# A change to a kernel

A Trainium2 kernel in Tile. Each change is traced through the code before it is run; then its result is given, and at the end why.

## The inputs

From the reference program:

~~~python
D_MODEL = 1024
BATCH = 1
SEQ = 2048
DEPTH = 1
GLA_HEADS = 4
GLA_DK = 64
GLA_DV = 128
GLA_QK_WIDTH = GLA_HEADS * GLA_DK
GLA_WIDTH = GLA_HEADS * GLA_DV
GATE_RANK = 16
GATE_NORMALIZER = 16.0
CHUNK = 64
CONV_WIDTH = D_MODEL // 2
CONV_GROUPS = 8
CONV_K = 3
MIX_WIDTH = GLA_WIDTH + CONV_WIDTH
D_FF = int(math.ceil(8 * D_MODEL / 3 / 256) * 256)
NORM_EPS = 1e-6
COL_Q = GLA_QK_WIDTH
COL_K = GLA_QK_WIDTH
COL_V = GLA_WIDTH
COL_G = GLA_WIDTH
COL_A = GATE_RANK
COL_CB = CONV_WIDTH
COL_CC = CONV_WIDTH
COL_CH = CONV_WIDTH
IN_COLS = COL_Q + COL_K + COL_V + COL_G + COL_A + COL_CB + COL_CC + COL_CH
kernel_name = "hymba_gla_shortconv_block"
_drawn_inputs = setup_inputs
def setup_inputs(seed: int = 0) -> dict:
    key = jax.random.key(seed)
    ks = jax.random.split(key, 16)
    f32 = jnp.float32
    n = lambda k, shape, scale: (jax.random.normal(k, shape, f32) * scale)
    return {
        "x": n(ks[0], (BATCH, SEQ, D_MODEL), 1.0),
        "norm1_g": 1.0 + n(ks[1], (DEPTH, D_MODEL), 0.02),
        "w_in": n(ks[2], (DEPTH, D_MODEL, IN_COLS), D_MODEL ** -0.5),
        "w_gate_up": n(ks[3], (DEPTH, GATE_RANK, GLA_QK_WIDTH), GATE_RANK ** -0.5),
        "b_gate": n(ks[4], (DEPTH, GLA_QK_WIDTH), 0.01),
        "gla_norm_g": 1.0 + n(ks[5], (DEPTH, GLA_DV), 0.02),
        "conv_w": n(ks[6], (DEPTH, CONV_K, CONV_WIDTH), CONV_K ** -0.5),
        "w_out": n(ks[7], (DEPTH, MIX_WIDTH, D_MODEL), MIX_WIDTH ** -0.5),
        "norm2_g": 1.0 + n(ks[8], (DEPTH, D_MODEL), 0.02),
        "w_ffn_gate": n(ks[9], (DEPTH, D_MODEL, D_FF), D_MODEL ** -0.5),
        "w_ffn_up": n(ks[10], (DEPTH, D_MODEL, D_FF), D_MODEL ** -0.5),
        "w_ffn_down": n(ks[11], (DEPTH, D_FF, D_MODEL), D_FF ** -0.5),
        "norm_f_g": 1.0 + n(ks[12], (D_MODEL,), 0.02),
    }
def setup_inputs(seed=0):
    import zlib
    import numpy as np
    out = dict(_drawn_inputs(seed))
    spreads = {}
    factors = {'b_gate': 8.0, 'gla_norm_g': 6.834, 'norm2_g': 4.98, 'norm_f_g': 2.887}
    for name, (base, spread) in spreads.items():
        noise = np.random.default_rng([zlib.crc32(name.encode()), seed]).standard_normal(out[name].shape)
        drawn = base * np.exp(spread * noise) if base else spread * noise
        out[name] = __import__('jax').numpy.asarray(drawn.astype(out[name].dtype))
    for name, factor in factors.items():
        out[name] = (out[name] * factor).astype(out[name].dtype)
    return out
~~~

## The kernel

This version passes the check below.

~~~python
from itertools import chain
import concourse.bass as bass
import concourse.tile as tile
from concourse import mybir
from concourse._compat import with_exitstack
from concourse.masks import make_identity
F32 = mybir.dt.float32
F32R = mybir.dt.float32r
U32 = mybir.dt.uint32
AF = mybir.ActivationFunctionType
ALU = mybir.AluOpType
PSUM = bass.MemoryType.PSUM
DRAM = bass.MemoryType.DRAM
P = 128
D = 1024
SEQ = 2048
PB = 512
NB = SEQ // PB
KD = D // P
PT = PB // P
HEADS = 4
DFF = 2816
NF = DFF // P
EPS = 1e-6
PRODUCTS = [
    ("A11", "B11"), ("S1", "T1"), ("A12", "B21"), ("S2", "T2"),
    ("S3", "T3"), ("A22", "T4"), ("S4", "B22"),
]
WIDE = (0, 1, 2, 3, 4, 6)
C_G1, C_G2, C_GF, C_BG, C_GN, C_CW = 0, 8, 16, 24, 26, 27
N_SMALL = 39
@with_exitstack
def tile_hymba_block(ctx, tc, x, xt, win, wa, wgu, wout, wffn, wdown, small, out):
    nc = tc.nc
    act, dve, pool, pe = nc.scalar, nc.vector, nc.gpsimd, nc.tensor
    def pool_of(name, bufs, **kw):
        return ctx.enter_context(tc.tile_pool(name=name, bufs=bufs, **kw))
    const = pool_of("const", 1)
    opp = pool_of("opp", 28)
    rawp = pool_of("rawp", 2)
    wqp = pool_of("wqp", 5)
    tp = pool_of("tp", 10)
    bx = pool_of("bx", 8)
    tiny = pool_of("tiny", 2)
    ps = pool_of("ps", 8, space=PSUM)
    dram = pool_of("dram", 1, space=DRAM)
    ident = const.tile([P, P], F32, name="ident")
    make_identity(nc, ident)
    ones = const.tile([P, P], F32, name="ones")
    dve.memset(ones[:], 1.0)
    mask = const.tile([P, 2, P], F32, name="mask")
    dve.memset(mask[:], 1.0)
    pool.affine_select(
        out=mask[:], in_=mask[:], compare_op=ALU.is_ge, fill=0.0, base=0,
        pattern=[[0, 2], [1, P]], channel_multiplier=-1,
    )
    one_t = ones[:, 0:1]
    sml = const.tile([P, N_SMALL], F32, name="sml")
    nc.sync.dma_start(sml[:], small)
    wgu_sb = const.tile([P, 256], F32, name="wgu_sb")
    wa_sb = const.tile([P, KD, 32], F32, name="wa_sb")
    scores = const.tile([P, HEADS, P], F32, name="scores")
    dve.memset(scores[:], 0.0)
    carry = const.tile([P, HEADS, P], F32, name="carry")
    dve.memset(carry[:], 0.0)
    state = [const.tile([P, P], F32, name=f"state{i}") for i in range(2)]
    halo = const.tile([P, 4, 2], F32, name="halo")
    dve.memset(halo[:], 0.0)
    def scratch(name, n):
        return [
            [dram.tile([P, PB], F32, name=f"{name}{b}_{i}") for i in range(n)] for b in range(NB)
        ]
    s_kq, s_d, s_v, s_g = scratch("sk", 4), scratch("sd", 2), scratch("sv", 4), scratch("sg", 4)
    s_mix, s_x1, s_act = scratch("sm", 4), scratch("sx", KD), scratch("sa", NF)
    s_gla = [dram.tile([P, HEADS, PB], F32, name=f"sgla{b}") for b in range(NB)]
    s_rb = [dram.tile([P, PB], F32, name=f"srb{b}") for b in range(NB)]
    def col(c):
        return sml[:, c : c + 1]
    def bank(name="mm"):
        return ps.tile([P, PB], F32, name=name, tag="mm")
    def tt(name):
        return tp.tile([P, PB], F32, name=name, tag="t")
    def bt(name, shape=(P, PB)):
        return bx.tile(list(shape), F32, name=name, tag="b")
    def load(dst, src):
        nc.sync.dma_start(dst, src)
    def store(dst, src):
        nc.scalar.dma_start(dst, src)
    def split(src, hi, lo):
        act.activation(hi, src, AF.Copy)
        dve.tensor_tensor(lo, src, hi.bitcast(F32), ALU.subtract)
    def rsqrt(y, v, l, y0):
        act.activation(l, v, AF.Ln)
        act.activation(y0, l, AF.Exp, scale=-0.5)
        dve.tensor_tensor(l, y0, y0, ALU.mult)
        dve.scalar_tensor_tensor(l, l, -0.5, v, ALU.mult, ALU.mult)
        dve.scalar_tensor_tensor(y, l, 1.5, y0, ALU.add, ALU.mult)
    def column_rstd(ssq, n):
        tot = bank("tot")
        pe.matmul(tot[:], ones[:], ssq[:], start=True, stop=True)
        v, l, y0 = bt("v"), bt("l"), bt("y0")
        dve.tensor_scalar(v[:], tot[:], 1.0 / n, EPS, ALU.mult, ALU.add)
        rsqrt(v[:], v[:], l[:], y0[:])
        return v
    background = []
    pace = [0]
    def step():
        while background:
            try:
                next(background[0])
                return
            except StopIteration:
                background.pop(0)
    def tick():
        pace[0] += 1
        if pace[0] % 2 == 0:
            step()
    def drain_background(until=lambda: False):
        while background and not until():
            step()
    def split_op(src):
        o = opp.tile([P, 2, PB], F32R, name="op", tag="op")
        split(src, o[:, 0, :], o[:, 1, :])
        return o
    def build(quad):
        ops = {b: [] for _, b in PRODUCTS}
        for k in range(4):
            def put(n, src):
                ops[n].append(split_op(src[:]))
            b11 = quad(k, 0)
            put("B11", b11)
            b12 = quad(k, 1)
            t1 = bt("t1")
            pool.tensor_tensor(t1[:], b12[:], b11[:], ALU.subtract)
            put("T1", t1)
            b21 = quad(k + 4, 0)
            put("B21", b21)
            b22 = quad(k + 4, 1)
            pool.tensor_tensor(t1[:], b22[:], t1[:], ALU.subtract)
            put("T2", t1)
            pool.tensor_tensor(b12[:], b22[:], b12[:], ALU.subtract)
            put("T3", b12)
            pool.tensor_tensor(t1[:], t1[:], b21[:], ALU.subtract)
            put("T4", t1)
            put("B22", b22)
        return ops
    def weight_quarter(src):
        h = wqp.tile([P, 2, PB], F32R, name="wq", tag="wq")
        split(src, h[:, 0, :], h[:, 1, :])
        return h
    def unit_weights(src):
        raw = rawp.tile([P, 4, PB], F32, name="raw", tag="raw")
        load(raw[:], src)
        a11, a12, a22, a21 = [raw[:, i, :] for i in range(4)]
        s1 = rawp.tile([P, PB], F32, name="s1", tag="s1", bufs=1)[:]
        w = {"A11": weight_quarter(a11)}
        pool.tensor_tensor(s1, a21, a22, ALU.add)
        w["S1"] = weight_quarter(s1)
        w["A12"] = weight_quarter(a12)
        pool.tensor_tensor(a21, a11, a21, ALU.subtract)
        pool.tensor_tensor(a11, s1, a11, ALU.subtract)
        w["S2"] = weight_quarter(a11)
        w["S3"] = weight_quarter(a21)
        w["A22"] = weight_quarter(a22)
        pool.tensor_tensor(a12, a12, a11, ALU.subtract)
        w["S4"] = weight_quarter(a12)
        return w
    def product_step(o, w, op, k, first):
        c = slice(k * P, (k + 1) * P)
        wh, wl = w[:, 0, c], w[:, 1, c]
        xh, xl = op[k][:, 0, :], op[k][:, 1, :]
        pe.matmul(o[:], wh, xh, start=first and k == 0, stop=False, skip_group_check=True)
        pe.matmul(o[:], wh, xl, start=False, stop=False, skip_group_check=True)
        pe.matmul(o[:], wl, xh, start=False, stop=k == 3, skip_group_check=True)
    def unit(src, ops, wide=()):
        w = unit_weights(src)
        o = [None] * 7
        def mul(i, bank_of=None):
            if i in wide:
                return
            o[i] = bank() if bank_of is None else o[bank_of]
            n, m = PRODUCTS[i]
            for k in range(4):
                product_step(o[i], w[n], ops[m], k, bank_of is None)
            tick()
        for i in wide:
            o[i] = bank()
        for k in range(4 if wide else 0):
            for i in wide:
                n, m = PRODUCTS[i]
                product_step(o[i], w[n], ops[m], k, True)
        mul(0)
        p1 = tt("p1")
        act.activation(p1[:], o[0][:], AF.Copy)
        mul(1)
        if wide:
            mul(2)
            c11 = tt("c11")
            dve.tensor_tensor(c11[:], o[2][:], p1[:], ALU.add)
        else:
            mul(2, 0)
            c11 = o[0]
        mul(3)
        u2 = tt("u2")
        dve.tensor_tensor(u2[:], o[3][:], p1[:], ALU.add)
        if wide:
            mul(4)
            dve.tensor_tensor(p1[:], u2[:], o[4][:], ALU.add)
        else:
            mul(4, 3)
            dve.tensor_tensor(p1[:], o[3][:], p1[:], ALU.add)
        c22 = tt("c22")
        dve.tensor_tensor(c22[:], o[1][:], p1[:], ALU.add)
        mul(5)
        dve.tensor_tensor(p1[:], p1[:], o[5][:], ALU.subtract)
        if wide:
            dve.tensor_tensor(u2[:], u2[:], o[1][:], ALU.add)
            mul(6)
        else:
            mul(6, 1)
        dve.tensor_tensor(u2[:], u2[:], o[6 if wide else 1][:], ALU.add)
        return [(0, 0, c11, not wide), (1, 1, c22, False), (1, 0, p1, False), (0, 1, u2, False)]
    def settled(c, in_psum):
        if not in_psum:
            return c
        s = tt("c11")
        act.activation(s[:], c[:], AF.Copy)
        return s
    def silu(c, in_psum):
        s = tt("sg") if in_psum else c
        act.activation(s[:], c[:], AF.Silu)
        return s
    rbs = {}
    def row_stats(b):
        ssq = tiny.tile([P, PT, 2], F32, name="ssq", tag="ssq")
        for t in range(PT):
            for e in range(2):
                xn = bt("xn")
                r0 = b * PB + t * P
                load(xn[:], x[r0 : r0 + P, e * PB : (e + 1) * PB])
                act.activation(xn[:], xn[:], AF.Square, accum_out=ssq[:, t, e : e + 1])
            yield
        v, l, y0 = [tiny.tile([P, PT], F32, name=n, tag=n) for n in ("msq", "rl", "ry")]
        dve.tensor_tensor(v[:], ssq[:, :, 0], ssq[:, :, 1], ALU.add)
        dve.tensor_scalar(v[:], v[:], 1.0 / D, EPS, ALU.mult, ALU.add)
        rsqrt(v[:], v[:], l[:], y0[:])
        rb_ps = bank("rb_ps")
        for t in range(PT):
            rep = tiny.tile([P, P], F32, name="rep", tag="rep")
            dve.tensor_copy(rep[:], v[:, t : t + 1].to_broadcast([P, P]))
            pe.transpose(rb_ps[:, t * P : (t + 1) * P], rep[:], ident[:])
        rb = tiny.tile([P, PB], F32, name="rb2", tag="rb")
        act.activation(rb[:], rb_ps[:], AF.Copy)
        if b < 2:
            rbs[b] = rb
        else:
            store(s_rb[b][:], rb[:])
    def scaled(src, g, rb):
        h = bt("h")
        load(h[:], src)
        dve.scalar_tensor_tensor(h[:], h[:], g, rb[:], ALU.mult, ALU.mult)
        return h
    def build_h(half):
        a = [bank("a_ps") for _ in range(2)]
        for j in range(2):
            b = 2 * half + j
            if b not in rbs:
                rbs[b] = tiny.tile([P, PB], F32, name="rb2", tag="rb")
                load(rbs[b][:], s_rb[b][:])
        def quad(k, j):
            h = scaled(xt[2 * half + j, :, k, :], col(C_G1 + k), rbs[2 * half + j])
            p0 = 32 * (k % 4)
            pe.matmul(
                a[j][p0 : p0 + 32, :], wa_sb[:, k, :], h[:], start=k < 4, stop=k >= 4,
                tile_position=(0, p0), skip_group_check=True,
            )
            return h
        ops = build(quad)
        a_sb = [bt("a_sb") for _ in range(2)]
        for j in range(2):
            act.activation(a_sb[j][:], a[j][:], AF.Copy)
            background.append(forget_gate(2 * half + j, a_sb[j]))
        return ops
    def forget_gate(b, a_sb):
        em, dn, el = [
            tiny.tile([P, 2, PT], F32, name=n, tag=n, bufs=4) for n in ("em", "dn", "el")
        ]
        for i in range(2):
            z = bank("z")
            pe.matmul(z[:], wgu_sb[:, i * P : (i + 1) * P], a_sb[:], start=True, stop=True)
            bg = col(C_BG + i)
            t1, t2 = bt("g1"), bt("g2")
            act.activation(t1[:], z[:], AF.Abs, bias=bg)
            dve.tensor_scalar(t2[:], z[:], bg, 0.0, ALU.add, ALU.min)
            act.activation(t1[:], t1[:], AF.Exp, scale=-1.0)
            act.activation(t1[:], t1[:], AF.Ln, bias=one_t)
            dve.tensor_tensor(t2[:], t2[:], t1[:], ALU.subtract)
            for t in range(PT):
                s = slice(t * P, (t + 1) * P)
                dve.tensor_tensor_scan(t1[:, s], ones[:], t2[:, s], 0.0, ALU.mult, ALU.add)
            bs = t1.rearrange("p (a b) -> p a b", b=P)
            dd = t2.rearrange("p (a b) -> p a b", b=P)
            act.activation(em[:, i, :], bs[:, :, 63], AF.Exp, scale=1.0 / 16.0)
            dve.tensor_tensor(dd, bs, bs[:, :, 63:64].to_broadcast([P, PT, P]), ALU.subtract)
            act.activation(el[:, i, :], dd[:, :, P - 1], AF.Exp, scale=1.0 / 16.0)
            dve.tensor_tensor(dn[:, i, :], em[:, i, :], el[:, i, :], ALU.mult)
            store(s_d[b][i][:], t2[:])
            yield
        decays[b] = em, dn, el
    def in_proj(half, ops):
        def units():
            for u in range(12):
                yield unit(win[u], ops, WIDE if u == 0 and half == 0 else ())
        units = units()
        for dst, i0 in ((s_kq, 0), (s_kq, 2), (s_v, 0), (s_v, 2)):
            for r, j, c, p in next(units):
                store(dst[2 * half + j][i0 + r][:], settled(c, p)[:])
        for i0 in (0, 2):
            for r, j, c, p in next(units):
                store(s_g[2 * half + j][i0 + r][:], silu(c, p)[:])
        background.append(gla_half(half))
        for i0 in (0, 2):
            cc = {(r, j): settled(c, p) for r, j, c, p in next(units)}
            ch = {(r, j): c for r, j, c, _ in next(units)}
            for r in range(2):
                i = i0 + r
                for j in range(2):
                    s = tp.tile([P, PB + 2], F32, name="u", tag="t")
                    dve.tensor_tensor(s[:, 2:], ch[r, j][:], cc[r, j][:], ALU.mult)
                    dve.tensor_copy(s[:, 0:2], halo[:, i, :])
                    dve.tensor_copy(halo[:, i, :], s[:, PB : PB + 2])
                    y = cc[r, j]
                    dve.tensor_scalar(y[:], s[:, 0:PB], col(C_CW + i), None, ALU.mult)
                    for n in (1, 2):
                        dve.scalar_tensor_tensor(
                            y[:], s[:, n : n + PB], col(C_CW + 4 * n + i), y[:], ALU.mult, ALU.add
                        )
            for r, j, c, _ in next(units):
                y = cc[r, j]
                dve.tensor_tensor(y[:], c[:], y[:], ALU.mult)
                store(s_mix[2 * half + j][i0 + r][:], y[:])
    def gla_half(half):
        chunks = [(b, t) for b in (2 * half, 2 * half + 1) for t in range(PT)]
        nxt = gla_load(*chunks[0])
        for n, (b, t) in enumerate(chunks):
            cur = nxt
            s = gla_scores(b, t, *cur)
            yield
            if n + 1 < len(chunks):
                nxt = gla_load(*chunks[n + 1])
            o = gla_outputs(b, t, *s)
            yield
            gla_finish(b, t, *o)
            done.add((b, t))
            yield
    decays = {}
    done = set()
    def gla_load(b, t):
        s = slice(t * P, (t + 1) * P)
        kq, dd, vt, g = (
            bt("kq", (P, 4, P)), bt("dd", (P, 2, P)), bt("vt", (P, 4, P)), bt("gt", (P, 4, P))
        )
        for dst, src in ((kq, s_kq), (dd, s_d), (vt, s_v), (g, s_g)):
            for i, r in enumerate(src[b]):
                load(dst[:, i, :], r[:, s])
        e = bt("ee", (P, 4, P))
        act.activation(e[:, 0:2, :], dd[:], AF.Exp, scale=-1.0 / 16.0)
        act.activation(e[:, 2:4, :], dd[:], AF.Exp, scale=1.0 / 16.0)
        dve.tensor_tensor(kq[:, 0:2, :], kq[:, 0:2, :], e[:, 0:2, :], ALU.mult)
        dve.scalar_tensor_tensor(
            kq[:, 2:4, :], kq[:, 2:4, :], 0.125, e[:, 2:4, :], ALU.mult, ALU.mult
        )
        return kq, vt, g
    def gla_scores(b, t, kq, vt, g):
        sc = [ps.tile([P, 2, P], F32, name="sc", tag="mm") for _ in range(2)]
        for i in range(2):
            for e in range(2):
                r = slice(64 * e, 64 * e + 64)
                pe.matmul(sc[e][:, i, :], kq[r, i, :], kq[r, 2 + i, :], start=True, stop=True)
        smv = scores.rearrange("p (i e) c -> p e i c", e=2)
        for e in range(2):
            dve.copy_predicated(smv[:, e], mask[:].bitcast(U32), sc[e][:])
        kt_ps = ps.tile([P, 2, P], F32, name="kt_ps", tag="mm")
        for i in range(2):
            pe.transpose(kt_ps[:, i, :], kq[:, i, :], ident[:])
        v_ps = ps.tile([P, HEADS, P], F32, name="v_ps", tag="mm")
        for h in range(HEADS):
            pe.transpose(v_ps[:, h, :], vt[:, h, :], ident[:])
        kt = bt("kt", (P, 2, P))
        act.activation(kt[:], kt_ps[:], AF.Copy)
        v = bt("v", (P, HEADS, P))
        act.activation(v[:], v_ps[:], AF.Copy)
        if b or t:
            em = decays[b][0]
            for h in range(HEADS):
                i, r = h // 2, slice(64 * (h % 2), 64 * (h % 2) + 64)
                act.activation(carry[r, h, :], state[i][r, :], AF.Copy, scale=em[r, i, t : t + 1])
        return kq, kt, v, g
    def gla_outputs(b, t, kq, kt, v, g):
        first = b == 0 and t == 0
        _, dn, el = decays[b]
        o = ps.tile([P, HEADS, P], F32, name="o_ps", tag="mm")
        for h in range(HEADS):
            pe.matmul(o[:, h, :], v[:, h, :], scores[:, h, :], start=True, stop=first)
            if not first:
                pe.matmul(o[:, h, :], carry[:, h, :], kq[:, 2 + h // 2, :], start=False, stop=True)
        if b < NB - 1 or t < PT - 1:
            kv = ps.tile([P, 2, P], F32, name="kv", tag="mm")
            for i in range(2):
                for e in range(2):
                    pe.matmul(
                        kv[64 * e : 64 * e + 64, i, :], kt[:, i, 64 * e : 64 * e + 64],
                        v[:, 2 * i + e, :], start=True, stop=True,
                    )
            for i in range(2):
                last = el[:, i, t : t + 1]
                if first:
                    dve.tensor_scalar(state[i][:], kv[:, i, :], last, None, ALU.mult)
                else:
                    kvs = tiny.tile([P, P], F32, name="kvs", tag="kvs")
                    dve.tensor_scalar(kvs[:], kv[:, i, :], last, None, ALU.mult)
                    dve.scalar_tensor_tensor(
                        state[i][:], state[i][:], dn[:, i, t : t + 1], kvs[:], ALU.mult, ALU.add
                    )
        o2 = o.rearrange("p h c -> p (h c)")
        osb, sq = bt("osb"), bt("sq")
        act.activation(osb[:], o2, AF.Copy)
        act.activation(sq[:], o2, AF.Square)
        return osb, sq, g
    def gla_finish(b, t, osb, sq, g):
        rs = column_rstd(sq, P)
        dve.scalar_tensor_tensor(osb[:], osb[:], col(C_GN), rs[:], ALU.mult, ALU.mult)
        ov = osb.rearrange("p (h c) -> p h c", c=P)
        dve.tensor_tensor(ov, ov, g[:], ALU.mult)
        store(s_gla[b][:, :, t * P : (t + 1) * P], ov)
    def plain_weights(src, n):
        raw = rawp.tile([P, 4, PB], F32, name="raw", tag="raw")
        load(raw[:, 0:n, :], src)
        for i in range(n):
            h = weight_quarter(raw[:, i, :])
            for k in range(4):
                yield h[:, 0, k * P : (k + 1) * P], h[:, 1, k * P : (k + 1) * P]
    def sum_squares(ssq, y, first):
        if first:
            act.activation(ssq[:], y[:], AF.Square)
        else:
            q = tt("q")
            act.activation(q[:], y[:], AF.Square)
            pool.tensor_tensor(ssq[:], ssq[:], q[:], ALU.add)
    def build_mix(half):
        ops = []
        for k in range(KD):
            pair = []
            for j in range(2):
                b = 2 * half + j
                m = bt("m")
                load(m[:], s_gla[b][:, k, :] if k < HEADS else s_mix[b][k - HEADS][:])
                pair.append(split_op(m[:]))
            ops.append(pair)
        return ops
    def rb_later(ssq, b):
        yield
        rb = column_rstd(ssq, D)
        store(s_rb[b][:], rb[:])
        yield
    def out_proj(half, ops):
        ssq = [tiny.tile([P, PB], F32, name=f"ssx{j}", tag=f"ssx{j}", bufs=1) for j in range(2)]
        ws = chain.from_iterable(plain_weights(wout[u], 4) for u in range(4))
        for d0 in range(0, KD, 2):
            o = {(e, j): bank() for e in range(2) for j in range(2)}
            for k in range(KD):
                for e in range(2):
                    wh, wl = next(ws)
                    for j in range(2):
                        m = ops[k][j]
                        pe.matmul(o[e, j][:], wh, m[:, 0, :], start=k == 0, stop=False)
                        pe.matmul(o[e, j][:], wh, m[:, 1, :], start=False, stop=False)
                    for j in range(2):
                        pe.matmul(
                            o[e, j][:], wl, ops[k][j][:, 0, :], start=False, stop=k == KD - 1
                        )
                tick()
            for e in range(2):
                for j in range(2):
                    b, dt = 2 * half + j, d0 + e
                    y = tt("y")
                    load(y[:], xt[b, :, dt, :])
                    dve.tensor_tensor(y[:], y[:], o[e, j][:], ALU.add)
                    store(s_x1[b][dt][:], y[:])
                    sum_squares(ssq[j], y, dt == 0)
        for j in range(2):
            background.append(rb_later(ssq[j], 2 * half + j))
    def build_h2(half):
        rb = []
        for j in range(2):
            r = tiny.tile([P, PB], F32, name="rb2", tag="rb")
            load(r[:], s_rb[2 * half + j][:])
            rb.append(r)
        return build(lambda k, j: scaled(s_x1[2 * half + j][k][:], col(C_G2 + k), rb[j]))
    def ffn_up(half, ops):
        for m in range(NF // 2):
            us = unit(wffn[2 * m], ops, range(7) if m == 0 else ())
            sg = {(r, j): silu(c, p) for r, j, c, p in us}
            for r, j, c, _ in unit(wffn[2 * m + 1], ops):
                s = sg[r, j]
                dve.tensor_tensor(s[:], c[:], s[:], ALU.mult)
                store(s_act[2 * half + j][2 * m + r][:], s[:])
    def build_act(b):
        ops = []
        for f in range(NF):
            a = bt("av")
            load(a[:], s_act[b][f][:])
            ops.append(split_op(a[:]))
        return ops
    def ffn_down(b, ops):
        ssq = tiny.tile([P, PB], F32, name="ssx0", tag="ssx0", bufs=1)
        ws = chain.from_iterable(plain_weights(wdown[u], 4) for u in range(11))
        ys = []
        for d0 in range(0, KD, 4):
            o = [bank() for _ in range(4)]
            for f in range(NF):
                for e in range(4):
                    wh, wl = next(ws)
                    pe.matmul(o[e][:], wh, ops[f][:, 0, :], start=f == 0, stop=False)
                    pe.matmul(o[e][:], wh, ops[f][:, 1, :], start=False, stop=False)
                    pe.matmul(o[e][:], wl, ops[f][:, 0, :], start=False, stop=f == NF - 1)
                tick()
            for e in range(4):
                y = tt("y")
                load(y[:], s_x1[b][d0 + e][:])
                dve.tensor_tensor(y[:], y[:], o[e][:], ALU.add)
                sum_squares(ssq, y, d0 + e == 0)
                ys.append(y)
        def finish():
            yield
            rb = column_rstd(ssq, D)
            for dt in range(KD):
                y = ys[dt]
                dve.scalar_tensor_tensor(y[:], y[:], col(C_GF + dt), rb[:], ALU.mult, ALU.mult)
                store(out[b, :, dt, :], y[:])
            yield
        background.append(finish())
    load(wa_sb[:], wa)
    load(wgu_sb[:], wgu)
    background.extend([row_stats(0), row_stats(1)])
    drain_background()
    for half in range(2):
        ops = build_h(half)
        if half == 0:
            background.extend([row_stats(2), row_stats(3)])
        in_proj(half, ops)
    for half in range(2):
        drain_background(lambda: (2 * half + 1, PT - 1) in done)
        out_proj(half, build_mix(half))
    for half in range(2):
        ffn_up(half, build_h2(half))
        for j in range(2):
            ffn_down(2 * half + j, build_act(2 * half + j))
    drain_background()
_INS = ["x", "xt", "win", "wa", "wgu", "wout", "wffn", "wdown", "small"]
_OUTS = [((NB, P, KD, PB), "float32")]
def _layout(i):
    import numpy as np
    c = np.ascontiguousarray
    x = np.asarray(i["x"])[0]
    w = np.asarray(i["w_in"])[0]
    q, k, v, g, a = 0, 256, 512, 1024, 1536
    cb, cc, ch = 1552, 2064, 2576
    def tiles(m, c0):
        return m[:, c0 : c0 + P].reshape(-1, P, P)
    def unit(m, c0, c1):
        t0, t1 = tiles(m, c0), tiles(m, c1)
        quads = [t0[:4], t0[4:], t1[4:], t1[:4]]
        return np.stack(quads).transpose(2, 0, 1, 3).reshape(P, 4, PB)
    win = [unit(w, s, s + P) for s in (k, q, v, v + 256, g, g + 256)]
    for i0 in (0, 256):
        win += [unit(w, s + i0, s + i0 + P) for s in (cc, ch, cb)]
    wa = np.zeros((P, KD, 32), w.dtype)
    wa[:, :, :16] = w[:, a : a + 16].reshape(KD, P, 16).transpose(1, 0, 2)
    wgu = np.zeros((4, 32, 256), w.dtype)
    wgu[:, :16] = np.asarray(i["w_gate_up"])[0]
    wg, wu = np.asarray(i["w_ffn_gate"])[0], np.asarray(i["w_ffn_up"])[0]
    ff = []
    for m in range(NF // 2):
        ff += [unit(s, 2 * m * P, (2 * m + 1) * P) for s in (wg, wu)]
    def stream(m, n, group):
        t = np.stack([tiles(m, d * P) for d in range(KD)])
        t = t.reshape(KD // group, group, -1, P, P).transpose(0, 2, 1, 3, 4).reshape(n, 16, P, P)
        return t.transpose(0, 2, 1, 3).reshape(n, P, 4, PB)
    small = np.concatenate(
        [
            np.asarray(i["norm1_g"])[0].reshape(8, P),
            np.asarray(i["norm2_g"])[0].reshape(8, P),
            np.asarray(i["norm_f_g"]).reshape(8, P),
            np.asarray(i["b_gate"])[0].reshape(2, P),
            np.asarray(i["gla_norm_g"])[0].reshape(1, P),
            np.asarray(i["conv_w"])[0].reshape(12, P),
        ]
    ).T
    return {
        "x": c(x),
        "xt": c(x.reshape(NB, PB, KD, P).transpose(0, 3, 2, 1)),
        "win": c(np.stack(win)),
        "wa": wa,
        "wgu": wgu.reshape(P, 256),
        "wout": c(stream(np.asarray(i["w_out"])[0], 4, 2)),
        "wffn": c(np.stack(ff)),
        "wdown": c(stream(np.asarray(i["w_ffn_down"])[0], 11, 4)),
        "small": c(small),
    }
def kernel(**inputs):
    import numpy as _np
    import concourse.bacc as _bacc
    import concourse.tile as _tile
    from concourse import mybir as _mybir
    from concourse.bass_utils import run_bass_kernel_spmd as _run
    nc = _bacc.Bacc("TRN2", target_bir_lowering=False, num_devices=1)
    given = _layout(inputs)
    arrays, args = {}, []
    for name in _INS:
        a = given[name]
        arrays[f"in_{name}_dram"] = a
        args.append(
            nc.dram_tensor(
                f"in_{name}_dram", a.shape, _mybir.dt.from_np(a.dtype), kind="ExternalInput"
            ).ap()
        )
    for i, (shape, dtype) in enumerate(_OUTS):
        dt = _mybir.dt.from_np(_np.dtype(dtype))
        args.append(nc.dram_tensor(f"out_{i}_dram", shape, dt, kind="ExternalOutput").ap())
    with _tile.TileContext(nc, schedule_with_timeline_sim=True) as tc:
        tile_hymba_block(tc, *args)
    r = _run(nc, [arrays], core_ids=[0])
    o = r.results[0]["out_0_dram"]
    return o.transpose(0, 3, 2, 1).reshape(1, SEQ, D)
~~~

## The check

Each version is built for the chip and then run in the instruction-level simulator with its race detector on. The run must end, and the outputs must be finite and agree with the reference within bounds. A version can fail by a data race, a semaphore race, a deadlock, NaN or inf, wrong values, a read of memory that it has not written, or a refusal by the build. The simulator fills memory that was never written with NaN and refuses most reads of bytes that still belong to an earlier tile. Tile gives a tile its slot at its first write; tiles of one tag take their slots in the order in which the code first writes them, while other ready work may be reordered; a deadlock over slots is found when the kernel is built.

## Change 1, to the kernel above

~~~diff
--- before.py
+++ after.py
@@ -98,10 +98,10 @@
     def column_rstd(ssq, n):
         tot = bank("tot")
         pe.matmul(tot[:], ones[:], ssq[:], start=True, stop=True)
-        v, l, y0 = bt("v"), bt("l"), bt("y0")
-        dve.tensor_scalar(v[:], tot[:], 1.0 / n, EPS, ALU.mult, ALU.add)
-        rsqrt(v[:], v[:], l[:], y0[:])
-        return v
+        l, y0 = bt("l"), bt("y0")
+        dve.tensor_scalar(ssq[:], tot[:], 1.0 / n, EPS, ALU.mult, ALU.add)
+        rsqrt(ssq[:], ssq[:], l[:], y0[:])
+        return ssq
     background = []
     pace = [0]
     def step():
@@ -189,6 +189,7 @@
             for i in wide:
                 n, m = PRODUCTS[i]
                 product_step(o[i], w[n], ops[m], k, True)
+            step()
         mul(0)
         p1 = tt("p1")
         act.activation(p1[:], o[0][:], AF.Copy)
@@ -357,21 +358,18 @@
     done = set()
     def gla_load(b, t):
         s = slice(t * P, (t + 1) * P)
-        kq, dd, vt, g = (
-            bt("kq", (P, 4, P)), bt("dd", (P, 2, P)), bt("vt", (P, 4, P)), bt("gt", (P, 4, P))
-        )
-        for dst, src in ((kq, s_kq), (dd, s_d), (vt, s_v), (g, s_g)):
-            for i, r in enumerate(src[b]):
+        kq, e, vt, g = [bt(n, (P, 4, P)) for n in ("kq", "ee", "vt", "gt")]
+        for dst, src in ((kq, s_kq[b]), (e[:, 2:4, :], s_d[b]), (vt, s_v[b]), (g, s_g[b])):
+            for i, r in enumerate(src):
                 load(dst[:, i, :], r[:, s])
-        e = bt("ee", (P, 4, P))
-        act.activation(e[:, 0:2, :], dd[:], AF.Exp, scale=-1.0 / 16.0)
-        act.activation(e[:, 2:4, :], dd[:], AF.Exp, scale=1.0 / 16.0)
+        act.activation(e[:, 0:2, :], e[:, 2:4, :], AF.Exp, scale=-1.0 / 16.0)
+        act.activation(e[:, 2:4, :], e[:, 2:4, :], AF.Exp, scale=1.0 / 16.0)
         dve.tensor_tensor(kq[:, 0:2, :], kq[:, 0:2, :], e[:, 0:2, :], ALU.mult)
         dve.scalar_tensor_tensor(
             kq[:, 2:4, :], kq[:, 2:4, :], 0.125, e[:, 2:4, :], ALU.mult, ALU.mult
         )
-        return kq, vt, g
-    def gla_scores(b, t, kq, vt, g):
+        return kq, e, vt, g
+    def gla_scores(b, t, kq, kt, v, g):
         sc = [ps.tile([P, 2, P], F32, name="sc", tag="mm") for _ in range(2)]
         for i in range(2):
             for e in range(2):
@@ -385,10 +383,8 @@
             pe.transpose(kt_ps[:, i, :], kq[:, i, :], ident[:])
         v_ps = ps.tile([P, HEADS, P], F32, name="v_ps", tag="mm")
         for h in range(HEADS):
-            pe.transpose(v_ps[:, h, :], vt[:, h, :], ident[:])
-        kt = bt("kt", (P, 2, P))
-        act.activation(kt[:], kt_ps[:], AF.Copy)
-        v = bt("v", (P, HEADS, P))
+            pe.transpose(v_ps[:, h, :], v[:, h, :], ident[:])
+        act.activation(kt[:, 0:2, :], kt_ps[:], AF.Copy)
         act.activation(v[:], v_ps[:], AF.Copy)
         if b or t:
             em = decays[b][0]
@@ -538,7 +534,8 @@
                 y = ys[dt]
                 dve.scalar_tensor_tensor(y[:], y[:], col(C_GF + dt), rb[:], ALU.mult, ALU.mult)
                 store(out[b, :, dt, :], y[:])
-            yield
+                if dt % 2:
+                    yield
         background.append(finish())
     load(wa_sb[:], wa)
     load(wgu_sb[:], wgu)
~~~

### Trace

1. Hunks in order.
- `column_rstd`: `v` goes. The result overwrites `ssq`, and only `l` and `y0` come from tag `b` (pool `bx`, 8 slots).
- `unit`: a `step()` after each `k` of the wide loop.
- `gla_load`: four `b` tiles `kq, e, vt, g`. `dd` is replaced by `e[:, 2:4, :]`, and `e` is returned.
- `gla_scores`: `kt` and `v` are no longer new tiles. They are `e` and `vt`, rewritten in place.
- `finish`: yields after each odd `dt`.

2. Does the in-place `column_rstd` compute the same numbers? `pe.matmul(tot[:], ones[:], ssq[:], ...)` reads `ssq`, then `dve.tensor_scalar(ssq[:], tot[:], ...)` writes it. In `rsqrt`, `l` becomes Ln, `y0` becomes Exp, `l` is squared and multiplied by the still intact `v`, and the last line writes `y`. The old code already passed `v` as both `y` and `v`. All operands are F32 in SBUF, with one PSUM input for the DVE. The values are right. The lifetime changes, however: `sq` used to die at the matmul and now lives to the end of `gla_finish`.

3. The `ssx0` and `ssx1` tags have `bufs=1`. Is the old `ssq` finished with before the next one is written? In `out_proj(1)` the first eight ticks give four steps whatever the parity. They take `rb_later` for blocks 0 and 1 through both of their parts, stores included. The first `sum_squares` comes after those eight ticks. In `ffn_down(1)`, `finish(0)` needs five productive steps, and eleven come before the first `sum_squares`. Both close on the tick counts.

4. The wide-loop `step()`: are there banks enough? In `in_proj(0)` six banks are open, plus one `z` at a time. The four steps run `forget_gate(0)` and `forget_gate(1)`, which have two yields each. In `ffn_up` seven banks are open plus one `tot`, which makes 8 of 8, and `tot` is freed by one DVE read. In `ffn_up(1)` the four steps run `finish(1)` as far as `dt` 5, so six of the eight `ys` are free before `p1`. Tag `t` then holds 2 + 4 of 10 slots. No fault here.

5. The in-place `e`: is a raw value lost? The loads fill `e[:, 2:4, :]` from the two tiles of `s_d[b]`. The first Exp reads that half into 0:2, and the second rewrites 2:4 over itself element by element. `kq` is multiplied by both halves before `act.activation(kt[:, 0:2, :], kt_ps[:], ...)` overwrites 0:2. `gla_outputs` reads only `kt[:, i, ...]` with i = 0, 1. The four transposes read `v` before the copy from `v_ps`. Tile tracks these dependencies, so the data are right.

6. Now the `b` slots, chunk by chunk. After `gla_scores(n)` the live tiles are kq, kt, v and g of n: 4. `gla_load(n+1)` adds 4, making 8. The matmuls of `gla_outputs(n)` release kq, kt and v, leaving 5. `osb` and `sq` make 7. Then `gla_finish(n)` calls `column_rstd`: `l` is the eighth and `y0` would be the ninth.

In the old code the next chunk kept only kq, vt and g once `dd` and the exponentials were spent. `sq` also died at the `tot` matmul, so g, osb and three tiles made 5, and `v, l, y0` made exactly 8.

7. Can `y0` get a slot some other way? `g`, `osb`, `sq` and `l` of chunk n all have accessors that follow `y0`. The tiles of chunk n+1 go only when the matmuls of `gla_outputs(n+1)` have read kq, kt and v. That work is later in the code but does not depend on `gla_finish(n)`. `tot` is also released without a `b` slot. Reordering could therefore rescue an ordinary chunk in the middle of `in_proj`, provided that the PSUM tag allows it.

8. Is there a chunk where it cannot? Count `in_proj(0)`. Unit 0 is wide in six products, so only `mul(5)` ticks: 1. Units 1 to 5 give 35, so `pace` is 36 when `gla_half(0)` is appended. The earlier background (two gates at 2 steps, two `row_stats` at 4, then the tail) is done within 13 steps, and 18 + 4 have been taken. Units 6 to 11 give 42 ticks, which is 21 steps. At three per chunk, chunks 0 to 6 are issued, and the last tick issues `gla_finish` of chunk 6. Chunk 7 is already loaded, because `nxt = gla_load(*chunks[n + 1])` ran with n = 6.

9. `gla_scores` and `gla_outputs` of chunk 7 come only at the second and fourth ticks of `in_proj(1)`, after `build_h(1)`. Follow the order of first writes.
- Tag `b`: ..., `osb`6, `sq`6, `l`6, `y0`6, then the `h` tiles of `build_h(1)`.
- Tag `mm`: ..., `tot`6, then the two `a_ps`, the first products of half 1, then `sc`, `kt_ps`, `v_ps`, `o_ps` of chunk 7.

`y0`6 needs a slot from kq7, e7 or vt7, so it needs the matmuls of `gla_outputs(7)`. Those need banks that come after `a_ps` in tag `mm`. The first write of `a_ps` is `pe.matmul(a[j][p0 : p0 + 32, :], wa_sb[:, k, :], h[:], ...)`, and `h` is a `b` tile whose first write comes after that of `y0`6. The cycle closes: y0, chunk 7 outputs, a_ps, h, y0.

10. Recheck the occupants at that point: g6, osb6, sq6, l6, kq7, e7, vt7, g7. That is eight of `bx = pool_of("bx", 8)`. g7 waits for `gla_finish(7)`, and e7 and vt7 are written again in `gla_scores(7)`. None can be released early, and no other slot exists.

11. Remaining place: the yields in `finish`. The last `drain_background()` empties the generator of block 3, so every output tile is stored. Nothing there.

12. Weighing: values, bounds and operands hold. The fault is slot exhaustion in tag `b`, caused by keeping `e` across the chunk. At chunk 6 of the first half it forms a cycle with the bank order on any schedule that keeps tag order. The forecast is that the build will find a deadlock over slots.

Verdict before the run: it deadlocks (chance of passing: 5 in 100).

### Result

The version deadlocked.

~~~text
DeadlockException: Deadlock detected!
Tile raw_3535 (needed by I-3536, InstDMACopy from kernel.py::86) is waiting for a slot of tag 'raw' (without tag= or offset=, a tile's tag is its name) of pool 'rawp' (bufs=2); all of that tag's slots are held by raw_3136, raw_3326.
Tile wq_3157 (needed by I-3158, InstActivation from kernel.py::90) is waiting for a slot of tag 'wq' (without tag= or offset=, a tile's tag is its name) of pool 'wqp' (bufs=5); all of that tag's slots are held by wq_3139, wq_3143, wq_3146, wq_3151, wq_3154.
Tile y0_2939 (needed by I-2942, InstActivation from kernel.py::94) is waiting for a slot of tag 'b' of pool 'bx' (bufs=8); all of that tag's slots are held by ee_2862, gt_2646, gt_2864, kq_2861, l_2938, osb_2903, sq_2904, vt_2863.
If the tiles on a line above must be live at the same time, raise bufs= for their tag or give some of them another tag.
  line 628, in kernel: with _tile.TileContext(nc, schedule_with_timeline_sim=True) as tc:
~~~

## Trying a fix

Steps 6 to 10 found it: `y0_2939` lacks a slot of `bx`, held by chunk 6's `gt_2646`, `osb_2903`, `sq_2904`, `l_2938` and chunk 7's `kq_2861`, `ee_2862`, `vt_2863`, `gt_2864`. The repair must drop one tile; `l` can reuse `tot`.

~~~diff
--- before.py
+++ after.py
@@ -99,7 +99,7 @@
         tot = bank("tot")
         pe.matmul(tot[:], ones[:], ssq[:], start=True, stop=True)
-        l, y0 = bt("l"), bt("y0")
+        y0 = bt("y0")
         dve.tensor_scalar(ssq[:], tot[:], 1.0 / n, EPS, ALU.mult, ALU.add)
-        rsqrt(ssq[:], ssq[:], l[:], y0[:])
+        rsqrt(ssq[:], ssq[:], tot[:], y0[:])
         return ssq
     background = []
~~~

`y0` becomes the eighth `b` tile, and chunk 7's four leave exactly four slots for `build_h(1)`, whose peak is `b12`, `t1`, `b21`, `b22`. Each instruction in `rsqrt` has at most one PSUM input, and `tot` is already read when Ln overwrites it. The risk is the bank held longer: seven wide banks plus `tot` still make eight, and its chain needs no other bank. A second hidden slot cycle remains possible but looks unlikely. Chance of passing: 88 in 100.

The patched version passed the check.

The run confirms that one tile fewer in `column_rstd` clears the deadlock and that the outputs agree; the patched version was not run on a chip. The patch cures the fault and keeps the rest of the change. It gives up the early release of the `tot` bank, now held until the last line of `rsqrt`. "The repair must drop one tile" is too strong: the message also names a larger `bufs=`, and a ninth slot, if there is room for it, would supply `y0`.

## Why change 1 failed

The deciding rule, from the check's description and the message: a tile gets its slot at its first write, tiles of one tag in code order, and waits while all slots are held. Before the change, `dd` and the exponentials were spent before the scores and `sq` died at the `tot` matmul, so the prefetched chunk held three tiles and `column_rstd` fitted in the eight slots.

On a chip. The build stops while the instructions are being ordered, so no program exists and nothing reaches a chip.

The trace in hindsight. The verdict was right. Steps 6, 8, 9 and 10 decided it. Recounted: 1 + 35 ticks before `gla_half(0)` is appended, 42 after, 21 steps, chunks 0 to 6; all hold.

Step 2 is false in "now lives to the end of `gla_finish`": the last read of `sq` is the `scalar_tensor_tensor` with `rs[:]`, before the multiply by `g` and the store. The count at `y0` is unaffected. Step 2 also misreads `rsqrt` in "`l` is squared": `dve.tensor_tensor(l, y0, y0, ALU.mult)` overwrites `l` with the square of `y0`; the conclusion about the values stands.

Step 7's remark that reordering could rescue a middle chunk was not run separately. The patched version bears out the count: with `l` out of tag `b` and the prefetch kept at four tiles, `y0` is the eighth, and no second fault showed. The passing run also agrees with steps 3, 4, 5 and 11, which found no fault in the other hunks.

To carry over. When a change merges tiles or writes a result in place, recount the live tiles of that tag at the next allocation, including tiles whose life grew. Do it especially where a prefetched chunk stays loaded across a phase boundary and its consumers come behind later tiles of the same tags.
